# A change to a kernel

A Trainium2 kernel in raw Bass. Each change is traced through the code before it is run; then its result is given, and at the end why.

## The inputs

From the reference program:

~~~python
D_MODEL = 1024
BATCH = 1
SEQ = 2048
DEPTH = 1
C_CONV = 512
CONV_WIDTH = 31
N_HEADS = 8
HEAD_DIM = 64
H_IDX = 8
D_IDX = 64
TOPK_MAX = 256
Q_BLOCK = 128
D_FF = 2816
N_BRANCH = 2
RMS_EPS = 1e-6
LN_EPS = 1e-5
IN_SIZES = (2 * C_CONV, N_HEADS * HEAD_DIM, HEAD_DIM, HEAD_DIM, H_IDX * D_IDX, D_IDX, H_IDX, N_BRANCH * D_MODEL)
N_IN = 2 * C_CONV + N_HEADS * HEAD_DIM + 2 * HEAD_DIM + H_IDX * D_IDX + D_IDX + H_IDX + N_BRANCH * D_MODEL
kernel_name = "hybrid_conformer_conv_dsa_gated_block"
_drawn_inputs = setup_inputs
def setup_inputs(seed: int = 0) -> dict:
    key = jax.random.key(seed)
    ks = jax.random.split(key, 20)
    f32 = jnp.float32
    def nrm(k, shape, fan_in):
        return jax.random.normal(k, shape, f32) * (fan_in ** -0.5)
    def gain(k, shape):
        return 1.0 + 0.02 * jax.random.normal(k, shape, f32)
    return {
        "x": jax.random.normal(ks[0], (BATCH, SEQ, D_MODEL), f32),
        "norm_mix": gain(ks[1], (DEPTH, D_MODEL)),
        "w_in": nrm(ks[2], (DEPTH, D_MODEL, N_IN), D_MODEL),
        "b_gate": 0.02 * jax.random.normal(ks[3], (DEPTH, N_BRANCH * D_MODEL), f32),
        "conv_w": nrm(ks[4], (DEPTH, CONV_WIDTH, C_CONV), CONV_WIDTH),
        "conv_b": 0.02 * jax.random.normal(ks[5], (DEPTH, C_CONV), f32),
        "conv_ln_g": gain(ks[6], (DEPTH, C_CONV)),
        "conv_ln_b": 0.02 * jax.random.normal(ks[7], (DEPTH, C_CONV), f32),
        "w_conv_out": nrm(ks[8], (DEPTH, C_CONV, D_MODEL), C_CONV),
        "w_attn_out": nrm(ks[9], (DEPTH, N_HEADS * HEAD_DIM, D_MODEL), N_HEADS * HEAD_DIM),
        "w_out": nrm(ks[10], (DEPTH, D_MODEL, D_MODEL), D_MODEL),
        "norm_ffn": gain(ks[11], (DEPTH, D_MODEL)),
        "w_ffn_gate": nrm(ks[12], (DEPTH, D_MODEL, D_FF), D_MODEL),
        "w_ffn_up": nrm(ks[13], (DEPTH, D_MODEL, D_FF), D_MODEL),
        "w_ffn_down": nrm(ks[14], (DEPTH, D_FF, D_MODEL), D_FF),
        "norm_final": gain(ks[15], (D_MODEL,)),
    }
def setup_inputs(seed=0):
    import zlib
    import numpy as np
    out = dict(_drawn_inputs(seed))
    spreads = {}
    factors = {'b_gate': 8.0,
     'conv_b': 4.221,
     'conv_ln_g': 6.853,
     'conv_ln_b': 8.0,
     'norm_ffn': 4.074,
     'norm_final': 2.862}
    for name, (base, spread) in spreads.items():
        noise = np.random.default_rng([zlib.crc32(name.encode()), seed]).standard_normal(out[name].shape)
        drawn = base * np.exp(spread * noise) if base else spread * noise
        out[name] = __import__('jax').numpy.asarray(drawn.astype(out[name].dtype))
    for name, factor in factors.items():
        out[name] = (out[name] * factor).astype(out[name].dtype)
    return out
~~~

## The kernel

This version passes the check below. Parts that the changes do not touch are left out, as marked.

~~~python
import concourse.bass as bass
from concourse import mybir
from concourse.bass import ds
from contextlib import ExitStack
def build_block(nc, A):
    f32, f32r = mybir.dt.float32, mybir.dt.float32r
    i32 = mybir.dt.int32
    ALU, ACT, AX = mybir.AluOpType, mybir.ActivationFunctionType, mybir.AxisListType
    P = 128
    SEQ, D = A["x"].shape[1], A["x"].shape[2]
    CC = A["conv_b"].shape[1]
    TAPS = A["conv_w"].shape[1]
    DFF = A["w_ffn_gate"].shape[2]
    HEADS, DH, TOPK = 8, 64, 256
    RMS_EPS, LN_EPS = 1e-6, 1e-5
    ROWS = 512
    GROUPS = SEQ // ROWS
    RT = ROWS // P
    KD = D // P
    KC = CC // P
    NF = DFF // P
# ... lines 22 to 26 left out
    BIG = 1.0e30
# ... lines 28 to 34 left out
    N_CONV, N_Q, N_GATE, N_CO = 2 * KC, 2 * HEADS * DH // P, KD, KC
# ... lines 36 to 40 left out
    A_CO = A_GA + N_GATE
    LEN = {"A": A_CO + N_CO, "C": HEADS * DH // P + KD, "F": 3 * NF}
# ... lines 43 to 47 left out
    for ph in ORDER:
# ... lines 49 to 51 left out
    def blocks(g):
        return range(RT * g, RT * g + RT)
    def picks(b):
        return (b + 1) * P > TOPK
    def units(b):
        n = (b + 1) * P
        return [(s, min(512, n - s)) for s in range(0, n, 512)]
# ... lines 59 to 72 left out
    qs_dram = nc.dram_tensor("q_scratch", (GROUPS, P, HEADS, ROWS), f32, kind="Internal").ap()
    ctx = ExitStack()
    with ctx:
        def sb(name, shape, dt):
            return ctx.enter_context(nc.sbuf_tensor(name, shape, dt))
        def region(first, second):
            with nc.sbuf_tensor(*first) as a:
                pass
            return a, sb(*second)
        def sem(name):
            return ctx.enter_context(nc.semaphore(name))
        attn, HT = region(("attn", [P, 2 * KD * ROWS], f32), ("HT", [P, 2, KD, ROWS], f32r))
        GAIN = attn[:, 6 * ROWS:8 * ROWS]
        NY = attn[:, KD * ROWS:2 * KD * ROWS].rearrange("p (t d) -> p t d", t=RT)
# ... lines 87 to 93 stand in the diff
        ATS = QI[:, :, :].rearrange("p (m a) n -> p m a n", m=2)
        KH = sb("KH", [P, SEQ], f32r)
        KL = sb("KL", [P, SEQ], f32r)
        IH = sb("IH", [P, SEQ], f32r)
        IL = sb("IL", [P, SEQ], f32r)
        VV = sb("VV", [P, 2, SEQ // P, DH], f32r)
        WH = sb("WH", [P, 2, 1024], f32r)
        WL = sb("WL", [P, 2, 1024], f32r)
        RAW = sb("RAW", [P, 2, 1024], f32)
        TMP, PT = region(("TMP", [P, 4, 512], f32), ("PT", [P, 2, 2, 512], f32r))
        W = sb("W", [P, KC * (ROWS + TAPS - 1) + KC * ROWS + KD * ROWS], f32)
        XT = W[:, 0:RT * D].rearrange("p (t d) -> p t d", t=RT)
        XN = W[:, RT * D:(RT + 2) * D].rearrange("p (t d) -> p t d", t=2)
# ... lines 107 to 109 left out
        ACC = W[:, KC * GW:KC * GW + KC * ROWS].rearrange("p (c n) -> p c n", c=KC)
        SGA = W[:, KC * GW + KC * ROWS:].rearrange("p (c n) -> p c n", c=KD)
        SC = W[:, 0:RT * SEQ].rearrange("p (t n) -> p t n", t=RT)
# ... lines 113 to 115 left out
        ident = sb("ident", [P, P], f32)
        identr = sb("identr", [P, P], f32r)
        meanm = sb("meanm", [P, P], f32)
        ones = sb("ones", [P, DH], f32)
        upper = sb("upper", [P, P], f32)
        dist = sb("dist", [P, 512], f32)
        vrow = W[0:44, W_USED + CC:W_USED + CC + P]
        vcol = sb("vcol", [P, 44], f32)
        cwrow = W[0:TAPS, W_USED:W_USED + CC]
        cw = sb("cw", [P, KC, 32], f32)
        wi = sb("wi", [P, RT, HEADS], f32)
        ssq = sb("ssq", [P, 4, 8], f32)
        m8 = sb("m8", [P, 8], f32)
        flags, ties = region(("flags", [P, 1024], mybir.dt.uint8), ("ties", [P, 512], mybir.dt.float16))
        key, bit = sb("key", [P, RT], i32), sb("bit", [P, RT], i32)
# ... lines 131 to 138 stand in the diff
        w_in_slot = [sem("w_arrived0"), sem("w_arrived1")]
        w_hi, w_lo, w_used = sem("w_hi"), sem("w_lo"), sem("w_used")
        consts_in, consts_pool, vec_psum, vec_ready = sem("consts_in"), sem("consts_pool"), sem("vec_psum"), sem("vec_ready")
        identr_ready = sem("identr_ready")
        dstep, astep, gstep = sem("dve_step"), sem("act_step"), sem("pool_step")
        x_in, ssq_done, rstd_done, sqrt_done = sem("x_in"), sem("ssq_done"), sem("rstd_done"), sem("sqrt_done")
        xn_ready, xn_used, t_hi, t_ready = sem("xn_ready"), sem("xn_used"), sem("t_hi"), sem("t_ready")
        sig_done, glu_done, conv_step, conv_free = sem("sig_done"), sem("glu_done"), sem("conv_step"), sem("conv_free")
        q_hi, q_free = sem("q_hi"), sem("q_free")
        kv_copied, kv_psum, v_hi, v_ready = sem("kv_copied"), sem("kv_psum"), sem("v_hi"), sem("v_ready")
        acc_ready, mean_psum, sq_done, var_psum, ln_sqrt, ln_ready = (sem("acc_ready"), sem("mean_psum"), sem("sq_done"),
                                                                      sem("var_psum"), sem("ln_sqrt"), sem("ln_ready"))
        xc_ready, sw_done, sw_hi, sw_ready = sem("xc_ready"), sem("sw_done"), sem("sw_hi"), sem("sw_ready")
        gate_free, gb_stage, gb_out, ma_done, ma_out = sem("gate_free"), sem("gb_stage"), [sem("gb_out0"), sem("gb_out1")], sem("ma_done"), [sem("ma_out0"), sem("ma_out1")]
# ... lines 153 to 159 stand in the diff
        gm_in, mg_sum, mg_hi, mg_ready = sem("gates_in"), sem("merged_sum"), sem("merged_hi"), sem("merged_ready")
        xr_in, wo_psum, x1_done, x1_out = sem("xr_in"), sem("wo_psum"), sem("x1_done"), sem("x1_out")
# ... lines 162 to 177 stand in the diff
        @block.sync
        def _(sp):
            def load(c, slot, dst, src):
                if not isinstance(c, int) or c >= 2:
                    sp.wait_ge(w_lo, c - 1)
                sp.dma_start(dst, src).then_inc(w_in_slot[slot], 16)
            def cols(slot, k):
                return RAW[:, slot, :].rearrange("p (k n) -> p k n", k=k)
            def store_rows(g):
                for i, t in enumerate(range(RT - 1, -1, -1)):
                    sp.wait_ge(f_gained, RT * g + i + 1)
                    sp.dma_start(out_v[:, RT * g + t, :], NY[:, t, :]).then_inc(y_out, 16)
            for ph, g in ORDER:
                c0 = BASE[ph, g]
# ... lines 192 to 239 left out
        def _(pool):
            steps = [0]
            def chained(ins):
                steps[0] += 1
                ins.then_inc(gstep, 1)
                pool.wait_ge(gstep, steps[0])
            def lo(c, slot):
                pool.wait_ge(w_hi, c + 1)
                nc.gpsimd.tensor_tensor(out=WL[:, slot, :], in0=RAW[:, slot, :], in1=WH[:, slot, :].bitcast(f32),
                                        op=ALU.subtract).then_inc(w_lo, 1)
            def lo_run(c0, n):
                with pool.Fori(0, n // 2) as i:
                    for u in range(2):
                        lo(c0 + u + 2 * i, u)
            chained(nc.gpsimd.memset(ident[:, :], 0.0))
            chained(nc.gpsimd.affine_select(out=ident[:, :], in_=ident[:, :], compare_op=ALU.not_equal, fill=1.0, base=0,
                                            pattern=[[-1, P]], channel_multiplier=1))
            nc.gpsimd.memset(meanm[:, :], 1.0 / CC)
            nc.gpsimd.memset(ones[:, :], 1.0)
            chained(nc.gpsimd.iota(dist[:, :], pattern=[[1, 512]], base=0, channel_multiplier=-1,
                                   allow_small_or_imprecise_dtypes=True))
            chained(nc.gpsimd.memset(upper[:, :], 0.0))
            nc.gpsimd.affine_select(out=upper[:, :], in_=upper[:, :], compare_op=ALU.is_ge, fill=MASKED, base=0,
                                    pattern=[[-1, P]], channel_multiplier=1).then_inc(consts_pool, 1)
            def hidden(n, base_h, up_to):
                pass
            h_done = 0
# ... lines 267 to 273 stand in the diff
                    base_h = h_done
                    def product(j):
                        s = j % 2
                        pool.wait_ge(sg_done, base_h + j + 1)
                        pool.wait_ge(up_done, base_h + j + 1)
                        nc.gpsimd.tensor_tensor(out=TMP[:, s, :], in0=TMP[:, s, :], in1=TMP[:, 2 + s, :],
                                                op=ALU.mult).then_inc(h_prod, 1)
                    def h_lo(j):
                        pool.wait_ge(h_hi, base_h + j + 1)
                        nc.gpsimd.tensor_tensor(out=HT[:, 1, j, :], in0=TMP[:, j % 2, :], in1=HT[:, 0, j, :].bitcast(f32),
                                                op=ALU.subtract).then_inc(h_ready, 1)
                    def add_row(i):
                        t, half = RT - 1 - i // 2, i % 2
                        pool.wait_ge(y_copied, y_done // 2 + i // 2 + 1)
                        xr = XR[:, t, 512 * half:512 * half + 512]
                        nc.gpsimd.tensor_tensor(out=xr, in0=xr, in1=YS[:, t, 512 * half:512 * half + 512],
                                                op=ALU.add).then_inc(y_added, 1)
# ... lines 291 to 333 left out
        def _(act):
            def hi(c, slot):
                if isinstance(c, int) and c >= TOTAL:
                    return
                half = (c // 2 if isinstance(c, int) else None)
# ... lines 339 to 379 left out
            for ph, g in ORDER:
                c0 = BASE[ph, g]
                if ph == "A":
# ... lines 383 to 405 left out
                    for j in range(N_Q):
# ... lines 407 to 413 left out
                        for e in range(2):
                            h = 2 * (j % 4) + e
                            scale = 2.0 ** (h + 1) * DH ** -0.5 if j < 4 else 1.0
                            nc.scalar.activation(dst[0:DH, h, :], PS[DH * e:DH * e + DH, 4 + j % 4, :], ACT.Copy,
                                                 scale=scale).then_inc(q_hi, 1)
                        hi(c + 2, c % 2)
                    for j, (dst, c) in enumerate(((KH, c0 + A_KV), (IH, c0 + A_KIWI))):
# ... lines 421 to 424 left out
                        nc.scalar.activation(TMP[:, 2 + j, :], PS[:, 4 + j, :], ACT.Copy,
                                             scale=1.0 if j == 0 else HEADS ** -0.5).then_inc(kv_copied, 1)
                        hi(c + 2, c % 2)
                    for d in range(KD):
# ... lines 429 to 434 left out
                        nc.scalar.activation(TMP[:, s, :], PS[:, d % 4, :], ACT.Sigmoid,
                                             bias=vcol[:, V_BG + KD + d:V_BG + KD + d + 1]).then_inc(gb_stage, 1)
# ... lines 437 to 444 left out
                    for d in range(KD):
                        c = c0 + A_GA + d
                        used(c)
                        nc.scalar.activation(SGA[:, d, :], PS[:, d % 4, :], ACT.Sigmoid,
                                             bias=vcol[:, V_BG + d:V_BG + d + 1]).then_inc(gate_free, 1)
# ... lines 450 to 460 left out
                    for c in range(KC):
                        act.wait_ge(ln_ready, KC * g + c + 1)
                        nc.scalar.activation(ACC[:, c, :], ACC[:, c, :], ACT.Silu, scale=vcol[:, V_LG + c:V_LG + c + 1],
                                             bias=vcol[:, V_LB + c:V_LB + c + 1]).then_inc(sw_done, 1)
                    for c in range(KC):
                        act.wait_ge(sw_done, KC * g + c + 1)
                        nc.scalar.activation(HT[:, 0, c, :], ACC[:, c, :], ACT.Copy).then_inc(sw_hi, 1)
# ... lines 468 to 475 left out
                    if g > 0:
                        act.wait_ge(q_free, 4 + (N_Q + 2) * (g + 1))
                        act.dma_start(qs_dram[g], QS[:, :, :].bitcast(f32)).then_inc(qs_out, 16)
                    for b in blocks(g):
                        if not picks(b):
                            continue
                        for h in range(HEADS):
                            for s, w in units(b):
                                act.wait_ge(idx_psum, idx_done + 1)
                                if idx_done >= 4:
                                    act.wait_ge(idx_sum, idx_done - 3)
                                nc.scalar.activation(TMP[:, idx_done % 4, 0:w], PS[:, idx_done % 8, 0:w], ACT.Relu,
# ... lines 488 to 539 stand in the diff
                    act.dma_start(MA[:, :, :], ma_dram[g]).then_inc(gm_in, 16)
                    act.dma_start(XR[:, :, :], x_v[:, RT * g:RT * g + RT, :]).then_inc(xr_in, 16)
                    for q in range(KC):
                        c = c0 + q
                        used(c)
                        hi(c + 2, c % 2)
                        for e in range(2):
                            d = 2 * q + e
                            act.wait_ge(mg_sum, KD * g + d + 1)
                            nc.scalar.activation(HT[:, 0, d, :], GB[:, d, :], ACT.Copy).then_inc(mg_hi, 1)
# ... lines 550 to 557 left out
                else:
# ... lines 559 to 563 left out
                    if g < GROUPS - 1:
                        act.wait_ge(idx_sum, sum(IDX_UNITS[:g + 2]))
# ... lines 566 to 616 left out
        def _(dve):
            steps = [0]
            def chained(ins):
                steps[0] += 1
                ins.then_inc(dstep, 1)
                dve.wait_ge(dstep, steps[0])
# ... lines 623 to 669 left out
            for ph, g in ORDER:
                c0 = BASE[ph, g]
                if ph == "A":
# ... lines 673 to 784 left out
                    with dve.Fori(0, 31) as i:
                        def turn(ins):
                            ins.then_inc(bit_step, 1)
# ... lines 788 to 800 left out
                    chained(nc.vector.tensor_scalar(room[:, :], count[:, :], -1.0, float(TOPK), ALU.mult, ALU.add))
                elif ph == "C":
                    def mask_unit(t, b, u):
                        s, w = units(b)[u]
                        sc, tie, kth = SC[:, t, s:s + w], ties[:, 0:w], cand[:, t:t + 1].bitcast(f32)
                        if picks(b):
                            chained(nc.vector.tensor_scalar(tie, sc, kth, None, ALU.is_equal))
                            chained(nc.vector.tensor_tensor_scan(tie, tie, tie, carry[:, 0:1] if u else 0.0, ALU.add, ALU.bypass))
                            if u + 1 < len(units(b)):
                                chained(nc.vector.tensor_copy(carry[:, 0:1], tie[:, w - 1:w]))
# ... lines 811 to 871 stand in the diff
                                                op=ALU.subtract).then_inc(at_ready, 1)
                    dve.wait_ge(gm_in, 32 * (g + 1))
                    for d in range(KD):
                        dve.wait_ge(w_used, c0 + d // 2 + 1)
                        chained(nc.vector.tensor_tensor(out=GB[:, d, :], in0=PS[:, d % 4, :], in1=GB[:, d, :], op=ALU.mult))
                        nc.vector.tensor_tensor(out=GB[:, d, :], in0=GB[:, d, :], in1=MA[:, d, :], op=ALU.add).then_inc(mg_sum, 1)
                        if d >= 1:
                            dve.wait_ge(mg_hi, KD * g + d)
                            nc.vector.tensor_tensor(out=HT[:, 1, d - 1, :], in0=GB[:, d - 1, :], in1=HT[:, 0, d - 1, :].bitcast(f32),
                                                    op=ALU.subtract).then_inc(mg_ready, 1)
                    dve.wait_ge(mg_hi, KD * (g + 1))
                    nc.vector.tensor_tensor(out=HT[:, 1, KD - 1, :], in0=GB[:, KD - 1, :], in1=HT[:, 0, KD - 1, :].bitcast(f32),
                                            op=ALU.subtract).then_inc(mg_ready, 1)
                    dve.wait_ge(xr_in, 16 * (g + 1))
                    dve.wait_ge(w_used, c0 + LEN["C"])
                    for t in range(RT):
                        nc.vector.tensor_tensor(out=XR[:, t, :], in0=PS[:, 2 * t:2 * t + 2, :].rearrange("p a n -> p (a n)"),
                                                in1=XR[:, t, :], op=ALU.add).then_inc(x1_done, 1)
                    rstd_rows()
                    transposed_lo(HF, V_FFN, 2 * g + 1)
                else:
                    dve.wait_ge(y_added, 2 * RT * (len(PARTS) - 1) * (g + 1))
                    for i, t in enumerate(range(RT - 1, -1, -1)):
                        if i == 0:
                            dve.wait_ge(y_psum, (RT - 1) * (len(PARTS) * (g + 1) - 1) + 1)
                        else:
                            dve.wait_ge(w_used, c0 + LEN["F"])
# ... lines 899 to 901 left out
        def _(pe):
            mm = nc.tensor.matmul
            def rows_t(n):
                for t in range(RT):
                    pe.wait_ge(xn_ready, RT * n + t + 1)
                    for k in range(KD):
                        ins = nc.tensor.transpose(PS[:, k, t * P:(t + 1) * P], XN[:, t % 2, k * P:(k + 1) * P], ident[:, :])
                    ins.then_inc(xn_used, 1)
            def col_chunk(c, slot, bank, src, ready=None, ready_at=0):
                pe.wait_ge(w_lo, c + 1)
                for k in range(KD):
# ... lines 913 to 917 left out
                    ins = mm(PS[:, bank, :], wl, src[:, 0, k, :], start=False, stop=k == KD - 1)
                ins.then_inc(w_used, 1)
            def half_chunk(c, slot, banks, src, ready=None, ready_at=0):
                pe.wait_ge(w_lo, c + 1)
                for e in range(2):
                    for k in range(KC):
                        if ready is not None:
                            pe.wait_ge(ready, ready_at + k + 1)
                        at = slice(k * 2 * P + e * P, k * 2 * P + (e + 1) * P)
# ... lines 927 to 929 left out
                        ins = mm(o, WL[:, slot, at], src(0, k), start=False, stop=k == KC - 1)
                ins.then_inc(w_used, 1)
            def row_chunk(c, slot, src, k, first, last, order, row_done=None, before=None):
                pe.wait_ge(w_lo, c + 1)
                for t in order:
                    if before is not None and t in before:
                        pe.wait_ge(*before[t])
                    for part in range(2):
                        lhs = src[:, part, k, t * P:(t + 1) * P]
                        for wt in ((WH, WL) if part == 0 else (WH,)):
                            for half in range(2):
                                ins = mm(PS[:, 2 * t + half, :], lhs, wt[:, slot, half * 512:(half + 1) * 512],
# ... lines 942 to 952 left out
            idx_done, head_done, pt_done, pair_done, h_done, part_done, masks = 0, 0, 0, 0, 0, 0, 0
            for ph, g in ORDER:
                c0 = BASE[ph, g]
                if ph == "A":
# ... lines 957 to 978 left out
                    for j in range(2):
                        for t in range(RT):
                            ins = nc.tensor.transpose(PS[:, 4 + j, t * P:(t + 1) * P], TMP[:, 2 + j, t * P:(t + 1) * P], ident[:, :])
# ... lines 982 to 989 left out
                    for c in range(KC):
                        ins = mm(PS[:, 6, :], meanm[:, :], ACC[:, c, :], start=c == 0, stop=c == KC - 1)
                    ins.then_inc(mean_psum, 1)
                    for c in range(KC):
                        pe.wait_ge(sq_done, KC * g + c + 1)
                        ins = mm(PS[:, 7, :], meanm[:, :], TMP[:, c, :], start=c == 0, stop=c == KC - 1)
                    ins.then_inc(var_psum, 1)
# ... lines 997 to 1004 left out
                    for t, b in enumerate(blocks(g)):
                        if not picks(b):
                            continue
                        for h in range(HEADS):
                            for s, w in units(b):
                                if idx_done >= 8:
                                    pe.wait_ge(idx_relu, idx_done - 7)
                                o, lhs = PS[:, idx_done % 8, 0:w], QI[:, h, t * P:(t + 1) * P]
                                mm(o, lhs, IH[:, s:s + w], start=True, stop=False)
                                mm(o, lhs, IL[:, s:s + w], start=False, stop=True).then_inc(idx_psum, 1)
                                idx_done += 1
                elif ph == "C":
                    if g > 0:
                        pe.wait_ge(qs_in, 16 * g)
                    if g == 0:
                        pe.wait_ge(idx_relu, IDX_UNITS[0])
# ... lines 1021 to 1095 stand in the diff
                        half_chunk(c0 + q, q % 2, [(2 * q) % 4, (2 * q + 1) % 4], lambda part, k: ATS[:, part, k, :],
                                   at_ready if q == 0 else None, HEADS // 2 * g)
                    pe.wait_ge(mg_sum, KD * (g + 1))
                    for k in range(KD):
                        pe.wait_ge(mg_ready, KD * g + k + 1)
                        row_chunk(c0 + KC + k, k % 2, HT, k, k == 0, k == KD - 1, range(RT))
# ... lines 1102 to 1105 left out
                else:
                    if g < GROUPS - 1:
                        pe.wait_ge(idx_relu, sum(IDX_UNITS[:g + 2]))
# ... lines 1109 to 1145 left out
~~~

## The check

Each version is built for the chip and then run in the instruction-level simulator with its race detector on. The run must end, and the outputs must be finite and agree with the reference within bounds. A version can fail by a data race, a semaphore race, a deadlock, NaN or inf, wrong values, a read of memory that it has not written, or a refusal by the build. The simulator fills memory that was never written with NaN and refuses most reads of bytes that still belong to an earlier tile. The race detector takes semaphore waits and drains, with what follows from them, as order. Queue order serves between TensorE's matmuls and transposes, except in the row-tile case below; on another engine it does not order a compute instruction's write after an earlier compute instruction's read, whatever the distance. It also counts as data races, when nothing orders them, two engines on one PSUM bank and 32-partition quadrant, reads included; two matmuls from different row tiles of one tiling mode into one bank and quadrant; and two Pool instructions in which different Q7 cores both read or both write the same 16 partitions, the cores being counted from each operand's start partition. A wait on an engine's compute instruction covers its earlier compute instructions. Most reads of SBUF or PSUM bytes last written under another tensor's name are refused, padding included.

## Change 1, to the kernel above

~~~diff
--- before.py
+++ after.py
@@ -87,7 +87,7 @@
         att = attn[:, 0:4 * ROWS].rearrange("p (j n) -> p j n", j=4)
         rsb = attn[:, 4 * ROWS:4 * ROWS + 2 * P].rearrange("p (s n) -> p s n", s=2)
         bcs = attn[:, 4 * ROWS + 2 * P:4 * ROWS + 4 * P].rearrange("p (s n) -> p s n", s=2)
-        probs, HF = region(("probs", [P, 2, 2, SEQ], f32), ("HF", [P, 2, KD, ROWS], f32r))
+        probs, HF = region(("probs", [P, 4 * SEQ], f32), ("HF", [P, 2, KD, ROWS], f32r))
         XR, QS = region(("XR", [P, RT, D], f32), ("QS", [P, HEADS, ROWS], f32r))
         YS, QI = region(("YS", [P, RT, D], f32), ("QI", [P, HEADS, ROWS], f32r))
         M = QI[:, :, :].rearrange("p (m a) n -> p m (a n)", m=2)
@@ -131,8 +131,9 @@
         cand, flip = sb("cand", [P, RT], i32), sb("flip", [P, RT], i32)
         cnt, count, room = sb("cnt", [P, RT, 2], f32), sb("count", [P, RT], f32), sb("room", [P, RT], f32)
         carry = sb("carry", [P, 1], f32)
-        mx = sb("mx", [P, 2, 2], f32)
-        den = sb("den", [P, 2, 2], f32)
+        part_max = sb("part_max", [P, 2, 4], f32)
+        mx = sb("mx", [P, 4, 2], f32)
+        den = sb("den", [P, 4, 2, 4], f32)
         rs = sb("rs", [P, 2, 2], f32)
         PS = ctx.enter_context(nc.psum_tensor("PS", [P, 8, 512], f32))
         V_MIX, V_FFN, V_BG, V_CB, V_LG, V_LB = 0, 8, 16, 32, 36, 40
@@ -153,7 +154,7 @@
         qs_out, qs_in = sem("qs_out"), sem("qs_in")
         idx_psum, idx_relu, idx_sum = sem("idx_psum"), sem("idx_relu"), sem("idx_sum")
         bit_step = sem("bit_step")
-        m_ready, s_psum, max_done, exp_done = sem("mask_ready"), sem("s_psum"), sem("max_done"), sem("exp_done")
+        marked, m0_ready, m_ready, s_psum, max_done, exp_done = sem("keys_marked"), sem("first_mask_ready"), sem("mask_ready"), sem("s_psum"), sem("max_done"), sem("exp_done")
         pt_psum, pt_hi, pt_ready, pt_used = sem("pt_psum"), sem("pt_hi"), sem("pt_ready"), sem("pt_used")
         rsb_ready, pv_psum, bc_done, att_done = sem("rsb_ready"), sem("pv_psum"), sem("bc_copied"), sem("att_done")
         at_hi, at_ready = sem("at_hi"), sem("at_ready")
@@ -162,16 +163,31 @@
         x1_in, sg_done, up_done, h_prod, h_hi, h_ready = sem("x1_in"), sem("silu_done"), sem("up_copied"), sem("h_product"), sem("h_hi"), sem("h_ready")
         y_psum, y_copied, y_added, ny_done = sem("y_psum"), sem("y_copied"), sem("y_added"), sem("ny_done")
         gain_in, f_ssq, f_rstd, f_scaled, f_gained, y_out = sem("gain_in"), sem("f_ssq"), sem("f_rstd"), sem("f_scaled"), sem("f_gained"), sem("y_out")
-        def s_bank(b, head):
-            return 2 * (head % 2) if len(units(b)) <= 2 else 0
-        def halves(b):
-            mid = min(b + 1, 2 * ((b + 3) // 4))
-            return [(0, mid), (mid, b + 1)]
-        PT_END = []
-        for b in range(SEQ // P):
-            for j in range(HEADS // 2):
-                PT_END.append((PT_END[-1] if PT_END else 0) + (b + 2) // 2)
-        MASK_END = [sum(len(units(a)) for a in range(b + 1)) for b in range(SEQ // P)]
+        def ways(g):
+            return (4, 2) if g < 2 else (2, 1)
+        def prob(g, i, e):
+            held = ways(g)[0]
+            n = 2 * SEQ // held
+            at = (i % held * 2 + e) * n
+            return probs[:, at:at + n]
+        def slots(g):
+            out, at = [], {}
+            for i in range(PAIRS):
+                n = RT * g + i // (HEADS // 2) + 1
+                mid = min(n, 2 * ((n + 3) // 4))
+                for half, (a, z) in enumerate(((0, mid), (mid, n))):
+                    at[i, half] = range(len(out), len(out) + (z - a + 1) // 2)
+                    out += [(i, k, min(2, z - k)) for k in range(a, z, 2)]
+            return out, at
+        PAIRS = RT * HEADS // 2
+        PT_BASE = [sum(len(slots(a)[0]) for a in range(g)) for g in range(GROUPS)]
+        EXP_BASE = [sum(2 * PAIRS * (a + 1) for a in range(g)) for g in range(GROUPS)]
+        def pt_end(g, i):
+            return PT_BASE[g] + slots(g)[1][i, 1].stop
+        def pt_hl(k, part, w):
+            s = k % 4
+            return PT[:, s, part, 0:w] if s < 2 else WL[:, s - 2, part * 512:part * 512 + w]
+        MASK_BASE = [sum((RT - 1) * (a + 1) for a in range(g)) for g in range(GROUPS)]
         def att_j(j):
             return att[:, j, 0:ROWS]
         block = ctx.enter_context(nc.Block())
@@ -267,7 +283,20 @@
             y_done = 0
             for ph, g in ORDER:
                 c0 = BASE[ph, g]
-                if ph in "AC":
+                if ph == "A":
+                    lo_run(c0, LEN[ph])
+                    continue
+                if ph == "C":
+                    for b in blocks(g)[1:]:
+                        for s, w in units(b):
+                            t = b % RT
+                            pool.wait_ge(marked, MASK_BASE[g] + (t - 1) * (g + 1) + s // 512 + 1)
+                            sc = SC[:, t, s:s + w]
+                            chained(nc.gpsimd.tensor_scalar(sc, sc, -BIG, float(s - b * P), ALU.mult, ALU.add))
+                            if t >= 2:
+                                pool.wait_ge(s_psum, EXP_BASE[g] + 2 * (HEADS // 2) * (g + 1) * (t - 1))
+                            nc.gpsimd.tensor_tensor(out=M[:, t % 2, s:s + w], in0=sc, in1=dist[:, 0:w], op=ALU.add).then_inc(m_ready, 1)
+                    pool.wait_ge(pt_used, pt_end(g, PAIRS - 1))
                     lo_run(c0, LEN[ph])
                     continue
                 for n in PARTS:
@@ -488,52 +517,50 @@
                                                      scale=DH ** -0.5).then_inc(idx_relu, 1)
                                 idx_done += 1
                 elif ph == "C":
-                    def evacuate(lo_t, hi_t):
-                        nonlocal pt_done
-                        for t2 in range(lo_t, hi_t, 2):
-                            w = min(2, hi_t - t2) * 2 * P
-                            s = pt_done % 2
-                            act.wait_ge(pt_psum, pt_done + 1)
-                            if pt_done >= 2:
-                                act.wait_ge(pt_used, pt_done - 1)
-                            nc.scalar.activation(PT[:, s, 0, 0:w], PS[:, 4 + s, 0:w], ACT.Copy).then_inc(pt_hi, 1)
-                            pt_done += 1
-                    def weigh(n):
-                        s = n % 2
+                    table, at = slots(g)
+                    held, lag = ways(g)
+                    U = g + 1
+                    def bc_copy(k):
+                        if k < 0 or k != at[table[k][0], 1].stop - 1:
+                            return
+                        i = table[k][0]
+                        n = PAIRS * g + i
                         act.wait_ge(pv_psum, n + 1)
                         if n >= 2:
                             act.wait_ge(att_done, 2 * (n - 1))
-                        nc.scalar.activation(bcs[:, s, :], PS[:, 6 + s, 2 * P:3 * P], ACT.Copy).then_inc(bc_done, 1)
-                    pairs = [(b, j) for b in blocks(g) for j in range(HEADS // 2)]
-                    for i, (b, j) in enumerate(pairs):
+                        nc.scalar.activation(bcs[:, n % 2, :], PS[:, 6 + n % 2, 2 * P:3 * P], ACT.Copy).then_inc(bc_done, 1)
+                    for i in range(PAIRS + lag):
                         for e in range(2):
-                            h = 2 * j + e
-                            n = (b + 1) * P
-                            act.wait_ge(max_done, head_done + 1)
-                            if e == 0 and pair_done >= 2:
-                                act.wait_ge(pt_psum, PT_END[pair_done - 2])
-                                act.wait_ge(rsb_ready, 2 * (pair_done - 1))
-                            nb = (len(units(b)))
-                            bank0 = s_bank(b, head_done)
-                            pr = pair_done % 2
-                            nc.scalar.activation(probs[:, pr, e, 0:n],
-                                                 PS[:, bank0:bank0 + nb, :].rearrange("p a n -> p (a n)")[:, 0:n], ACT.Exp,
-                                                 bias=mx[:, pr, e:e + 1], scale=2.0 ** -(h + 1),
-                                                 accum_out=den[:, pr, e:e + 1]).then_inc(exp_done, 1)
-                            head_done += 1
-                            if i > 0:
-                                evacuate(*halves(pairs[i - 1][0])[e])
-                        if i > 0:
-                            weigh(pair_done - 1)
-                        pair_done += 1
-                    for part in halves(pairs[-1][0]):
-                        evacuate(*part)
-                    weigh(pair_done - 1)
+                            banks = at[i - lag, e] if i >= lag else range(0)
+                            for u in range(max(U, len(banks))):
+                                if u < len(banks):
+                                    k = banks[u]
+                                    w = table[k][2] * 2 * P
+                                    act.wait_ge(pt_psum, PT_BASE[g] + k + 1)
+                                    if k >= 4:
+                                        act.wait_ge(pt_used, PT_BASE[g] + k - 3)
+                                    nc.scalar.activation(pt_hl(k, 0, w), PS[:, 4 + k % 2, 0:w], ACT.Copy).then_inc(pt_hi, 1)
+                                    bc_copy(k - 3)
+                                if u < U and i < PAIRS:
+                                    h = 2 * (i % (HEADS // 2)) + e
+                                    s, w = units(RT * g + i // (HEADS // 2))[u]
+                                    if u == 0:
+                                        act.wait_ge(max_done, 2 * (PAIRS * g + i) + e + 1)
+                                        if e == 0 and i >= held:
+                                            act.wait_ge(pt_psum, pt_end(g, i - held))
+                                            act.wait_ge(rsb_ready, 2 * (PAIRS * g + i - held + 1))
+                                    q = U * (2 * i + e) + u
+                                    nc.scalar.activation(prob(g, i, e)[:, s:s + w], PS[:, q % 4, 0:w], ACT.Exp,
+                                                         bias=mx[:, i % held, e:e + 1], scale=2.0 ** -(h + 1),
+                                                         accum_out=den[:, i % held, e, u:u + 1]).then_inc(exp_done, 1)
+                    for k in range(len(table) - 3, len(table)):
+                        bc_copy(k)
+                    pair_done = PAIRS * (g + 1)
                     for j in range(HEADS // 2):
                         if j == 0:
                             act.wait_ge(att_done, 2 * pair_done)
                         nc.scalar.activation(ATS[:, 0, j, :], att_j(j), ACT.Copy).then_inc(at_hi, 1)
-                    act.wait_ge(m_ready, MASK_END[RT * g + RT - 1])
+                    act.wait_ge(m_ready, MASK_BASE[g] + (RT - 1) * (g + 1))
                     for s in range(2):
                         act.wait_ge(ma_out[s], 16 * (g + 1) * KD // 2)
                     act.dma_start(GB[:, :, :], gb_dram[g]).then_inc(gm_in, 16)
@@ -811,61 +838,66 @@
                             chained(nc.vector.tensor_scalar(tie, tie, room[:, t:t + 1], None, ALU.is_gt))
                             chained(nc.vector.scalar_tensor_tensor(out=tie, in0=sc, scalar=kth, in1=tie, op0=ALU.is_le, op1=ALU.mult))
                             chained(nc.vector.scalar_tensor_tensor(out=sc, in0=sc, scalar=kth, in1=tie, op0=ALU.is_lt, op1=ALU.max))
-                        chained(nc.vector.tensor_scalar(sc, sc, -BIG, float(s - b * P), ALU.mult, ALU.add))
-                        if t >= 2:
-                            dve.wait_ge(s_psum, HEADS * (b - 1))
-                        nc.vector.tensor_tensor(out=M[:, t % 2, s:s + w], in0=sc, in1=dist[:, 0:w], op=ALU.add).then_inc(m_ready, 1)
-                    def evacuate(lo_t, hi_t):
-                        nonlocal pt_done
-                        for t2 in range(lo_t, hi_t, 2):
-                            w = min(2, hi_t - t2) * 2 * P
-                            s = pt_done % 2
-                            dve.wait_ge(pt_hi, pt_done + 1)
-                            nc.vector.tensor_tensor(out=PT[:, s, 1, 0:w], in0=PS[:, 4 + s, 0:w], in1=PT[:, s, 0, 0:w].bitcast(f32),
-                                                    op=ALU.subtract).then_inc(pt_ready, 1)
-                            pt_done += 1
-                    def weigh(n, b, j):
-                        s = n % 2
+                        if t > 0:
+                            nc.vector.tensor_copy(carry[:, 0:1], carry[:, 0:1]).then_inc(marked, 1)
+                        if t == 0:
+                            chained(nc.vector.tensor_scalar(sc, sc, -BIG, float(s - b * P), ALU.mult, ALU.add))
+                            nc.vector.tensor_tensor(out=M[:, 0, s:s + w], in0=sc, in1=dist[:, 0:w], op=ALU.add).then_inc(m0_ready, 1)
+                    table, at = slots(g)
+                    held, lag = ways(g)
+                    U = g + 1
+                    def weigh(k):
+                        if k < 0 or k != at[table[k][0], 1].stop - 1:
+                            return
+                        i = table[k][0]
+                        n = PAIRS * g + i
+                        t, j = i // (HEADS // 2), i % (HEADS // 2)
                         dve.wait_ge(bc_done, n + 1)
-                        t = b % RT
                         for e in range(2):
                             nc.vector.tensor_tensor(out=att[DH * e:DH * e + DH, j, t * P:(t + 1) * P],
-                                                    in0=PS[0:DH, 6 + s, e * P:(e + 1) * P], in1=bcs[DH * e:DH * e + DH, s, :],
+                                                    in0=PS[0:DH, 6 + n % 2, e * P:(e + 1) * P], in1=bcs[DH * e:DH * e + DH, n % 2, :],
                                                     op=ALU.mult).then_inc(att_done, 1)
-                    pairs = [(b, j) for b in blocks(g) for j in range(HEADS // 2)]
-                    for u in range(len(units(RT * g))):
+                    for u in range(U):
                         mask_unit(0, RT * g, u)
-                    for i, (b, j) in enumerate(pairs):
-                        pr = pair_done % 2
+                    for i in range(PAIRS + lag):
                         for e in range(2):
-                            h = 2 * j + e
-                            n = (b + 1) * P
-                            dve.wait_ge(s_psum, head_done + 1)
-                            nb = len(units(b))
-                            bank0 = s_bank(b, head_done)
-                            chained(nc.vector.tensor_reduce(mx[:, pr, e:e + 1],
-                                                            PS[:, bank0:bank0 + nb, :].rearrange("p a n -> p (a n)")[:, 0:n],
-                                                            op=ALU.max, axis=AX.X))
-                            nc.vector.tensor_scalar(mx[:, pr, e:e + 1], mx[:, pr, e:e + 1], -2.0 ** -(h + 1), None,
-                                                    ALU.mult).then_inc(max_done, 1)
-                            head_done += 1
-                            if i > 0:
-                                evacuate(*halves(pairs[i - 1][0])[e])
-                        if i > 0:
-                            weigh(pair_done - 1, *pairs[i - 1])
-                        if b % RT + 1 < RT and j < len(units(b + 1)):
-                            mask_unit(b % RT + 1, b + 1, j)
-                        dve.wait_ge(exp_done, 2 * pair_done + 2)
-                        chained(nc.vector.reciprocal(rs[:, pr, :], den[:, pr, :]))
-                        if pair_done >= 2:
-                            dve.wait_ge(pv_psum, pair_done - 1)
-                        for e in range(2):
-                            nc.vector.tensor_scalar(rsb[:, pr, DH * e:DH * e + DH], ones[:, :], rs[:, pr, e:e + 1], None,
-                                                    ALU.mult).then_inc(rsb_ready, 1)
-                        pair_done += 1
-                    for part in halves(pairs[-1][0]):
-                        evacuate(*part)
-                    weigh(pair_done - 1, *pairs[-1])
+                            if i < PAIRS:
+                                b, h = RT * g + i // (HEADS // 2), 2 * (i % (HEADS // 2)) + e
+                                top = mx[:, i % held, e:e + 1]
+                                if i >= held:
+                                    dve.wait_ge(exp_done, EXP_BASE[g] + 2 * U * (i - held + 1))
+                                for u, (s, w) in enumerate(units(b)):
+                                    q = U * (2 * i + e) + u
+                                    dve.wait_ge(s_psum, EXP_BASE[g] + q + 1)
+                                    ins = nc.vector.tensor_reduce(part_max[:, e, u:u + 1] if U > 1 else top, PS[:, q % 4, 0:w],
+                                                                  op=ALU.max, axis=AX.X)
+                                chained(ins)
+                                if U > 1:
+                                    chained(nc.vector.tensor_reduce(top, part_max[:, e, 0:U], op=ALU.max, axis=AX.X))
+                                nc.vector.tensor_scalar(top, top, -2.0 ** -(h + 1), None, ALU.mult).then_inc(max_done, 1)
+                            if i >= lag:
+                                for k in at[i - lag, e]:
+                                    w = table[k][2] * 2 * P
+                                    dve.wait_ge(pt_hi, PT_BASE[g] + k + 1)
+                                    nc.vector.tensor_tensor(out=pt_hl(k, 1, w), in0=PS[:, 4 + k % 2, 0:w],
+                                                            in1=pt_hl(k, 0, w).bitcast(f32), op=ALU.subtract).then_inc(pt_ready, 1)
+                                    weigh(k - 3)
+                                if e == 0:
+                                    n = PAIRS * g + i - lag
+                                    sums = den[:, (i - lag) % held, :, 0:U]
+                                    dve.wait_ge(exp_done, EXP_BASE[g] + 2 * U * (i - lag + 1))
+                                    chained(nc.vector.tensor_reduce(rs[:, n % 2, :], sums, op=ALU.add, axis=AX.X))
+                                    chained(nc.vector.reciprocal(rs[:, n % 2, :], rs[:, n % 2, :]))
+                                    if n >= 2:
+                                        dve.wait_ge(pv_psum, n - 1)
+                                    for f in range(2):
+                                        nc.vector.tensor_scalar(rsb[:, n % 2, DH * f:DH * f + DH], ones[:, :], rs[:, n % 2, f:f + 1],
+                                                                None, ALU.mult).then_inc(rsb_ready, 1)
+                        if i < PAIRS and i // (HEADS // 2) + 1 < RT and i % (HEADS // 2) < U:
+                            t = i // (HEADS // 2) + 1
+                            mask_unit(t, RT * g + t, i % (HEADS // 2))
+                    for k in range(len(table) - 3, len(table)):
+                        weigh(k)
                     for j in range(HEADS // 2):
                         dve.wait_ge(at_hi, HEADS // 2 * g + j + 1)
                         nc.vector.tensor_tensor(out=ATS[:, 1, j, :], in0=att_j(j), in1=ATS[:, 0, j, :].bitcast(f32),
@@ -1021,75 +1053,61 @@
                         pe.wait_ge(identr_ready, 1)
                     else:
                         pe.wait_ge(ny_done, RT * g)
-                    def transposed_pv(n, b, lo_t, hi_t):
-                        nonlocal pt_done
-                        pr = n % 2
-                        tiles = list(range(lo_t, hi_t, 2))
-                        pe.wait_ge(exp_done, 2 * (n + 1))
-                        def values(i, at):
-                            t2 = tiles[i]
-                            s = at % 2
-                            pe.wait_ge(pt_ready, at + 1)
-                            for k in range(t2, min(t2 + 2, b + 1)):
-                                o = PS[:, 6 + pr, 0:2 * P]
-                                vh, vl = VV[:, 0, k, :], VV[:, 1, k, :]
-                                ph_, pl_ = PT[:, s, 0, (k - t2) * 2 * P:(k - t2 + 1) * 2 * P], PT[:, s, 1, (k - t2) * 2 * P:(k - t2 + 1) * 2 * P]
-                                mm(o[0:DH, :], vh, ph_, start=k == 0, stop=False)
-                                mm(o[0:DH, :], vh, pl_, start=False, stop=False)
-                                ins = mm(o[0:DH, :], vl, ph_, start=False, stop=k == b)
-                            ins.then_inc(pt_used, 1)
-                        base = pt_done
-                        for i, t2 in enumerate(tiles):
-                            s = pt_done % 2
-                            if pt_done >= 2:
-                                pe.wait_ge(pt_ready, pt_done - 1)
-                            for k in range(t2, min(t2 + 2, b + 1)):
-                                for e in range(2):
-                                    at = (2 * (k - t2) + e) * P
-                                    ins = nc.tensor.transpose(PS[:, 4 + s, at:at + P], probs[:, pr, e, k * P:(k + 1) * P], ident[:, :])
-                            ins.then_inc(pt_psum, 1)
-                            pt_done += 1
-                            if i >= 1:
-                                values(i - 1, base + i - 1)
-                        if tiles:
-                            values(len(tiles) - 1, base + len(tiles) - 1)
-                    def finish(n):
-                        pr = n % 2
-                        pe.wait_ge(rsb_ready, 2 * n + 2)
-                        mm(PS[:, 6 + pr, 2 * P:3 * P], rsb[:, pr, :], ident[:, :], start=True, stop=True).then_inc(pv_psum, 1)
-                    pairs = [(b, j) for b in blocks(g) for j in range(HEADS // 2)]
-                    last = None
-                    for i, (b, j) in enumerate(pairs):
-                        t = b % RT
+                    table, at = slots(g)
+                    held, lag = ways(g)
+                    U = g + 1
+                    def transposes(k):
+                        i, k0, tiles = table[k]
+                        pe.wait_ge(exp_done, EXP_BASE[g] + 2 * U * (i + 1))
+                        if PT_BASE[g] + k >= 2:
+                            pe.wait_ge(pt_ready, PT_BASE[g] + k - 1)
+                        for a in range(tiles):
+                            for e in range(2):
+                                ins = nc.tensor.transpose(PS[:, 4 + k % 2, (2 * a + e) * P:(2 * a + e + 1) * P],
+                                                          prob(g, i, e)[:, (k0 + a) * P:(k0 + a + 1) * P], ident[:, :])
+                        ins.then_inc(pt_psum, 1)
+                    def values(k):
+                        if k < 0:
+                            return
+                        i, k0, tiles = table[k]
+                        n = PAIRS * g + i
+                        if k0 == 0 and n >= 2:
+                            pe.wait_ge(att_done, 2 * (n - 1))
+                        pe.wait_ge(pt_ready, PT_BASE[g] + k + 1)
+                        o = PS[0:DH, 6 + n % 2, 0:2 * P]
+                        end = RT * g + i // (HEADS // 2)
+                        for a in range(tiles):
+                            vh, vl = VV[:, 0, k0 + a, :], VV[:, 1, k0 + a, :]
+                            p_hi, p_lo = (pt_hl(k, part, 4 * P)[:, a * 2 * P:(a + 1) * 2 * P] for part in range(2))
+                            mm(o, vh, p_hi, start=k0 + a == 0, stop=False)
+                            mm(o, vh, p_lo, start=False, stop=False)
+                            ins = mm(o, vl, p_hi, start=False, stop=k0 + a == end)
+                        ins.then_inc(pt_used, 1)
+                        if k0 + tiles == end + 1:
+                            pe.wait_ge(rsb_ready, 2 * n + 2)
+                            mm(PS[:, 6 + n % 2, 2 * P:3 * P], rsb[:, n % 2, :], ident[:, :], start=True, stop=True).then_inc(pv_psum, 1)
+                    for i in range(PAIRS + lag):
                         for e in range(2):
-                            h = 2 * j + e
-                            if j == 0 and e == 0:
-                                pe.wait_ge(m_ready, MASK_END[b])
-                            back = 2 if len(units(b)) <= 2 and i * 2 + e >= 2 else 1
-                            if head_done >= back:
-                                pe.wait_ge(exp_done, head_done - back + 1)
-                            bank0 = s_bank(b, head_done)
-                            for u, (s, w) in enumerate(units(b)):
-                                o, lhs = PS[:, bank0 + u, 0:w], QS[:, h, t * P:(t + 1) * P]
-                                mm(o, lhs, KH[:, s:s + w], start=True, stop=False)
-                                mm(o, lhs, KL[:, s:s + w], start=False, stop=False)
-                                ins = mm(o, identr[:, :], M[:, t % 2, s:s + w], start=False, stop=True)
-                            ins.then_inc(s_psum, 1)
-                            head_done += 1
-                            if last is not None:
-                                n, lb = last
-                                if e == 0 and n >= 2:
-                                    pe.wait_ge(att_done, 2 * (n - 1))
-                                transposed_pv(n, lb, *halves(lb)[e])
-                                if e == 1:
-                                    finish(n)
-                        last = (pair_done, b)
-                        pair_done += 1
-                    n, lb = last
-                    pe.wait_ge(att_done, 2 * (n - 1))
-                    for part in halves(lb):
-                        transposed_pv(n, lb, *part)
-                    finish(n)
+                            if i < PAIRS:
+                                t, h = i // (HEADS // 2), 2 * (i % (HEADS // 2)) + e
+                                for u, (s, w) in enumerate(units(RT * g + t)):
+                                    if h == 0 and t == 0:
+                                        pe.wait_ge(m0_ready, g * (g + 1) // 2 + u + 1)
+                                    elif h == 0:
+                                        pe.wait_ge(m_ready, MASK_BASE[g] + (t - 1) * U + u + 1)
+                                    q = U * (2 * i + e) + u
+                                    if q >= 4:
+                                        pe.wait_ge(exp_done, EXP_BASE[g] + q - 3)
+                                    o, lhs = PS[:, q % 4, 0:w], QS[:, h, t * P:(t + 1) * P]
+                                    mm(o, lhs, KH[:, s:s + w], start=True, stop=False)
+                                    mm(o, lhs, KL[:, s:s + w], start=False, stop=False)
+                                    mm(o, identr[:, :], M[:, t % 2, s:s + w], start=False, stop=True).then_inc(s_psum, 1)
+                            if i >= lag:
+                                for k in at[i - lag, e]:
+                                    transposes(k)
+                                    values(k - 2)
+                    for k in range(len(table) - 2, len(table)):
+                        values(k)
                     for q in range(KC):
                         if q >= 2:
                             pe.wait_ge(mg_sum, KD * g + 2 * q - 2)
~~~

### Trace

1. Hunks in order.
- `probs` becomes flat `[P, 4*SEQ]`, still aliasing `HF`.
- `part_max` is new; `mx` and `den` grow.
- `marked` and `m0_ready` are new semaphores.
- `ways`, `prob`, `slots`, `pt_hl` (slots 2 and 3 in `WL`) and the base tables are new.
- Pool builds the masks for t ≥ 1 and delays `lo_run` in C.
- ACT does evacuation and exp per 512-wide unit, over banks 0-3 by `q % 4` and 4-5 by `k % 2`.
- DVE marks keys through a copy of `carry`, takes maxima per unit and sums `den`.
- PE has new score, transpose and value loops; banks 6-7 go by `n % 2`.

2. Sizes. For g < 2, `prob` has 4·2 pieces of 1024; g=1 needs at most 8·128 = 1024. For g ≥ 2 it has 2·2 pieces of 2048. Both fill 8192 elements exactly, as before. The other growth is 32 + 16 + 112 bytes per partition, too small to need a sum.

3. Counters.
- `EXP_BASE` adds 32(a+1) per group, which is 16 pairs × 2 heads × U units.
- `MASK_BASE` adds 3(a+1), for blocks t = 1 to 3.
- `m0_ready` waits for g(g+1)/2+u+1, the earlier groups' 1+2+..+g plus this unit.
- For g=0, i=0, `slots` has n=1 and mid=1: one slot in half 0, none in half 1, and `stop-1` still names slot 0.

4. Score banks. Does PE overwrite a bank being read? Unit q≥4 waits `exp_done` at `EXP_BASE[g] + q - 3`, so exp q-4 is complete. That exp followed `max_done`, so the DVE reduction was complete too. In g=3, head 1 unit 0 has q=4 and waits for exp 0. Closed. At group entry the kept `idx_relu` and `ny_done` waits stand.

5. Transposed banks and PT slots. `transposes(k)` waits for k-1 entries of `pt_ready`, so slot k-2 has left the bank. ACT writes `pt_hl(k, ...)` after `pt_used` k-3, so slot k-4 is consumed. For k < 4 the bytes belong to earlier phases. ACT first waits `pt_psum`, a PE increment behind every earlier weight matmul, which covers reads of `WL`. Pool holds its C weights behind `pt_wait`; the actual line is `pool.wait_ge(pt_used, pt_end(g, PAIRS - 1))`. PE's `pt_used` follows `pt_ready`, so the DVE read of the high part is also covered.

6. Could that delay deadlock the loads? `load(c)` waits `w_lo` at c-1, so chunks c0 and c0+1 can load before attention and c0+2 only after it. The order of other sync DMAs lies in lines left out; no cycle shows in print.

7. One-slot pairs at g=0, the tightest ordering. At slot k of pair n, DVE makes the low part, calls `weigh(k-3)`, then waits `pv_psum` n-1 for pair n-2. PE calls `values(k-2)`, which is pair n-2; it needs `rsb_ready` of that pair, already issued, and `att_done` for pair n-4, issued by `weigh` at slot k-1. ACT's `bc_copy(k-3)` needs `pv_psum` of n-3, issued at slot k-1. No cycle. At g=3 the previous pair ends at k-1 and `values(k-1)` runs at k+1; its `rsb` was made one iteration earlier. The tails call the last two or three slots exactly once.

8. Exp reuse. At i ≥ held ACT waits `pt_end(g, i - held)` and `rsb_ready` for that pair, so both `prob` and `den` are free. With held=2 and lag=1 both are produced at iteration i-1. `mx` is guarded by `exp_done` for pair i-held.

9. DVE hazards. The last of the `part_max` reductions is chained, and its wait covers the earlier ones. `rs` is rewritten two pairs later, with chained operations between. The `[P,2,U]` sum gives `[P,2]`. `rsb` waits for `pv_psum` n-1. These close.

10. Pool masks. `M` slot t%2 for t=2 waits for 8U scores, all of block t=0; for t=3, all of block 1. Pool's arithmetic follows `marked`, whose count (t-1)(g+1)+u+1 matches DVE's order. The immediates and SBUF operands suit GpSimd, which touches no PSUM here. `dist` was made by a chained Pool instruction. ACT waits for the full `m_ready` before filling `GB`.

11. The new read behind `marked`: `nc.vector.tensor_copy(carry[:, 0:1], carry[:, 0:1]).then_inc(marked, 1)`. Who writes `carry` before the first such copy? The printed writer is `chained(nc.vector.tensor_copy(carry[:, 0:1], tie[:, w - 1:w]))`, under `picks(b)` and `u + 1 < len(units(b))`.

12. Run g=0, i=0. `mask_unit(1, 1, 0)` is called with b=1, n=256. `picks(1)` is 256 > 256, false, so the picks body is skipped. Since t=1 > 0 the copy executes and reads `carry`. For b=2 and b=3, n is 384 and 512; `units` gives one piece, so `u + 1 < len(units(b))` is false again. The first printed write comes at b=5 in group 1: b=4 has t=0 with n=640 and two units, so `mask_unit(0, 4, 0)` actually writes it first. All three group-0 copies come before that.

13. Does some other line initialise `carry`? The Pool constants printed are `ident`, `meanm`, `ones`, `dist` and `upper`. In the old code the scan read `carry` only for u > 0, always after the write at u-1, so no initial value was needed. The opening DVE lines are left out; on what is printed, the bytes are unwritten. The value would not reach the output, since u=0 scans start at 0.0, but the read itself is of unwritten memory filled with NaN.

14. Correction to step 12: the first writer is b=4, not b=5. The conclusion is unaffected.

15. Forecast: the synchronisation closes where it is printed. The fault met first is the copy of `carry` in C of group 0, certain on every schedule unless an unseen line initialises it. It should be reported as a read of never-written memory, with NaN on the way as the nearest alternative.

Verdict before the run: it reads memory that it has not written, or goes out of bounds (chance of passing: 27 in 100).

### Result

The version read memory that it had not written, or went out of bounds.

~~~text
RuntimeError: Attempt to read data for sbuf tensor carry (id: 46) accessed memory that's uninitialized
~~~

## Trying a fix

Steps 11 to 14 found this fault: the message's sbuf tensor `carry` (id 46) is the source of the copy that increments `marked`, first at b=1, before `mask_unit(0, 4, 0)` writes it. The repair must write `carry` once beforehand; a memset at each mark would destroy the running count.

~~~diff
--- before.py
+++ after.py
@@ -858,4 +858,6 @@
                                                     in0=PS[0:DH, 6 + n % 2, e * P:(e + 1) * P], in1=bcs[DH * e:DH * e + DH, n % 2, :],
                                                     op=ALU.mult).then_inc(att_done, 1)
+                    if g == 0:
+                        chained(nc.vector.memset(carry[:, 0:1], 0.0))
                     for u in range(U):
                         mask_unit(0, RT * g, u)
~~~

The chained memset completes before any copy of `carry` in group 0, and every later copy finds bytes written. Scans at u=0 still start from 0.0, and later carries are written before use, so values stay. The extra `dstep` is counted by `chained`, and no space is added. `den` and `part_max` are read only at units already written. The remaining risk is a second fault, most likely in left-out load ordering against the delayed `lo_run`. Chance of passing: 77 in 100.

The patched version passed the check.

The run confirms that one early write of `carry` suffices and shows no second fault in the simulator; the patched version was not run on a chip. The patch cures the fault and gives up nothing of the change. "must write `carry` once beforehand" is too strong: in blocks that are not picked, such as b=1, a memset of `carry` could carry the `marked` increment, and in picked blocks the last `scalar_tensor_tensor` could. The copy remains only as a carrier. The forecast's worry over left-out load ordering was a guess that the run did not bear out.

## Why change 1 failed

The deciding rule is in the check: a version can fail by a read of memory that it has not written, and here it did so although the value reaches no output. The old kernel kept to it because its `mask_unit` read `carry` only in the scan for u > 0, after the write at u - 1.

By the code, a chip would not be harmed by this read: the garbage is copied onto itself, u = 0 scans start from 0.0, and later units read `carry` only after a fresh write.

The trace in hindsight. Steps 11 to 13 decided it, with the real cause. Step 12's "The first printed write comes at b=5" is false: it is b=4 with 640 columns and two units, as the same step goes on to say and step 14 confirms. Step 5's "`pt_wait`" names nothing in the code; the wait is on `pt_used`, as the same sentence quotes. Step 13 rested on left-out opening DVE lines, and the message settles that doubt: no unseen line wrote `carry` before the copy. Step 6 left the order of other sync DMAs unseen; the patched version, which keeps the delayed `lo_run`, shows no deadlock in the simulator.

To carry over. When an instruction is added only to carry a semaphore increment, check that the bytes it reads were written on every path that reaches it, above all for the first blocks, where conditional writers are skipped.
